# A change to a kernel

A Trainium2 kernel in raw Bass. Each change is traced through the code before it is run; then its result is given, and at the end why.

## The inputs

From the reference program:

~~~python
D_MODEL = 1024
BATCH = 1
SEQ = 512
DEPTH = 2
N_HEADS = 16
HEAD_DIM = 64
A_HEADS = 8
B_HEADS = 8
MOBA_BLOCK = 256
MOBA_TOPK = 3
MOBA_Q_CHUNK = 64
IDX_HEADS = 16
IDX_DIM = 64
DSA_TOPK_MAX = 256
DSA_Q_CHUNK = 128
DILATED_PATTERNS = ((128, 1), (512, 4), (2048, 16))
REL_BUCKETS = 32
REL_MAX_DIST = 128
D_FF = 2816
CONV_WIDTH = 3
RMS_EPS = 1e-6
DEPTH_2 = 1
CTX_LEN = 256
GRID_W = 64
BRANCH_WIDTH = 512
N_BRANCH = 3
A_KV_HEADS = 2
WINDOW = 128
B_KV_HEADS = 2
C_HEADS = 4
C_DK = 128
C_DV = 128
CHUNK = 64
BLOCK = 128
CONV_W = 3
ROPE_THETA = 10000.0
AXIS_ROPE_DIM = HEAD_DIM // 2
N_MOD = 6
EPS = 1e-6
NEG_BIG = -1e30
PROJ_SIZES = (A_HEADS * HEAD_DIM, A_KV_HEADS * HEAD_DIM, A_KV_HEADS * HEAD_DIM,
              B_HEADS * HEAD_DIM, B_KV_HEADS * HEAD_DIM, B_KV_HEADS * HEAD_DIM,
              C_HEADS * C_DK, C_HEADS * C_DK, C_HEADS * C_DK, C_HEADS * C_DV, C_HEADS * C_DV,
              N_BRANCH * D_MODEL)
PROJ_WIDTH = sum(PROJ_SIZES)
def setup_inputs(seed=0):
    out = dict(first_inputs(seed))
    for name, value in second_inputs(seed + 1).items():
        if name != "x":
            out[name + "_2"] = value
    return out
def setup_inputs(seed=0):
    import zlib
    import numpy as np
    out = dict(_drawn_inputs(seed))
    spreads = {}
    factors = {'idx_k_norm': 4.696,
     'attn_norm': 2.96,
     'final_norm': 2.809,
     'ctx_2': 4.4,
     'b_mod_2': 2.826,
     'norm_mix_2': 7.284,
     'norm_ffn_2': 9.971,
     'sink_a_2': 8.0,
     'qn_b_2': 8.0,
     'kn_b_2': 8.0,
     'gn_c_2': 8.0,
     'b_dw_2': 23.633}
    for name, (base, spread) in spreads.items():
        noise = np.random.default_rng([zlib.crc32(name.encode()), seed]).standard_normal(out[name].shape)
        drawn = base * np.exp(spread * noise) if base else spread * noise
        out[name] = jnp.asarray(drawn.astype(out[name].dtype))
    for name, factor in factors.items():
        out[name] = (out[name] * factor).astype(out[name].dtype)
    return out
~~~

## The kernel

This version passes the check below. Parts that the changes do not touch are left out, as marked.

~~~python
import math
from contextlib import ExitStack
import numpy as np
import concourse.bass as bass
from concourse import mybir
F = mybir.dt.float32
R = mybir.dt.float32r
U8 = mybir.dt.uint8
ALU = mybir.AluOpType
ACT = mybir.ActivationFunctionType
AX = mybir.AxisListType
S = 512
D = 1024
KD = 8
DFF = 2816
HALF = 11
CTX = 256
# ... lines 18 to 21 left out
TOEP = 640
# ... lines 23 to 38 left out
def weight_units():
# ... lines 40 to 53 left out
    out += [("wo1", m) for m in range(16)]
    block("up1", "dn1")
# ... lines 56 to 62 stand in the diff
            out.append(("win", 32 + 8 * n + m))
            out.append(("wbr", 8 * n + m))
# ... lines 65 to 67 left out
KTS = {"we": 8, "wi": 8, "wq1": 8, "win": 8, "wbr": 4, "wout": 8}
# ... lines 69 to 75 left out
    def up(self, step, by=1):
        self.n += by
        self.value[step] = self.n
        return self.sem, by
    def at(self, step):
        return self.sem, 0 if self.counting else self.value[step]
# ... lines 82 to 89 left out
        self.do, self.seen = do, {}
    def wait_ge(self, sem, value):
        if self.seen.get(id(sem), 0) < value:
            self.do.wait_ge(sem, value)
            self.seen[id(sem)] = value
def build(nc, t, out):
    ctx = ExitStack()
    with ctx:
        build_in(nc, t, out, ctx)
def build_in(nc, t, out, ctx):
    signals = []
    def signal(name):
        signals.append(Signal(ctx.enter_context(nc.semaphore(name))))
        return signals[-1]
    def several(name, n):
        return [signal(f"{name}{i}") for i in range(n)]
    base0 = (nc.sbuf_base + 63) // 64 * 64
    top = [base0]
    def sb(name, shape, dt=F, at=None):
        n = int(np.prod(shape[1:])) * (1 if dt == U8 else 4)
        n = (n + 63) // 64 * 64
        if at is None:
            off = top[0]
            top[0] += n
        else:
            off = at
        assert off + n <= nc.sbuf_usable_end, (name, off + n)
        return nc.alloc_sbuf_tensor_at(name, list(shape), dt, offset=off)
    psum = ctx.enter_context(nc.psum_tensor("psum", [128, 4096], F))
    ps = [psum[:, i * 1024:i * 1024 + 1024] for i in range(4)]
    bank = [psum[:, i * 512:i * 512 + 512] for i in range(8)]
# ... lines 121 to 140 left out
    sc1 = sb("sc1", [128, 64])
    sq = [sb(f"sq{i}", [128, S]) for i in range(2)]
    rs = sb("rs", [128, S])
    hf = [sb(f"hf{i}", [128, S]) for i in range(2)]
    eps_t = sb("eps_t", [128, 1])
    mn = sb("mn", [128, 16, 4])
    den = sb("den", [128, 16, 4])
    ssum = sb("ssum", [128, S])
# ... lines 149 to 192 left out
    mixed2 = sb("mixed2", [128, 8, S])
    yc_at = top[0]
# ... lines 195 to 201 left out
    aqT = sb("aqT", [128, 4, S])
    nothing = sb("nothing", [128, 1])
    top[0] = hc_at + 16384
    SP = sb("SP", [128, 2, 2, 769])
    PU_at = top[0]
    PU = sb("PU", [128, 12, 128])
    bqT = sb("bqT", [128, 4, S])
# ... lines 209 to 220 stand in the diff
    top[0] = hc_at + 16384
    uR = sb("uR", [128, 2, 128], R, at=tails[0])
# ... lines 223 to 245 left out
    def state(d, c):
        n_ = 4 * d + c
# ... lines 248 to 250 left out
    def C(name, a=0, b=None):
        lo, hi = CN[name]
        return cn[:, lo + a:(hi if b is None else lo + b)]
    def M(name, a=0, b=None):
        lo, hi = SM[name]
        return sm[:, lo + a:(hi if b is None else lo + b)]
    ident = C("ident")
    d_x, d_cn, d_sm = several("d_x", 4), signal("d_cn"), signal("d_sm")
# ... lines 259 to 265 stand in the diff
    rs_ln, rs_s, hf_s, hh_s, hs_s, hl_v, hl_p = (
        signal(x) for x in ("rs_ln", "rs_s", "hf_s", "hh_s", "hs_s", "hl_v", "hl_p"))
    tab, tab_v = signal("tab"), signal("tab_v")
    ik_sq, ik_mm, ik_ln, ik_rs, ik_k, ik_t, ik_w = (
        signal(x) for x in ("ik_sq", "ik_mm", "ik_ln", "ik_rs", "ik_k", "ik_t", "ik_w"))
    sc_mm, sc_rl, sc_acc, tk_s = signal("sc_mm"), signal("sc_rl"), signal("sc_acc"), signal("tk_s")
# ... lines 272 to 276 left out
    up_s, rt_mm, rt_c = signal("up_s"), signal("rt_mm"), signal("rt_c")
# ... lines 278 to 280 left out
    bl, rr_mm, rr_a = signal("bl"), signal("rr_mm"), signal("rr_a")
    rp_mm, rp_u, rp_c, rp_d = (signal(x) for x in ("rp_mm", "rp_u", "rp_c", "rp_d"))
    hn_s, hn_mm, hn_ln, hn_rs, hn_x = (signal(x) for x in ("hn_s", "hn_mm", "hn_ln", "hn_rs", "hn_x"))
    t6_mm, t6_c = signal("t6_mm"), signal("t6_c")
# ... lines 285 to 291 left out
        signal(x) for x in ("y_h", "y_lv", "y_lp", "m_g", "m_v", "m_p", "m_h", "m_l", "fin_s"))
    units = weight_units()
    at = {u: n for n, u in enumerate(units)}
# ... lines 295 to 302 left out
    def low_at(n):
        return w_lo.at(n)
    def sp_raw(sp, n):
        if n < len(units):
            if n >= NR:
                sp.wait_ge(*low_at(n - NR))
            sp.do.dma_start(flat_of(rawb, n), t[units[n][0]][units[n][1]]).then_inc(*d_raw[n % NR].up(n, 16))
    def ac_high(ac, n):
        if n < len(units):
            ac.wait_ge(*d_raw[n % NR].at(n))
            if n >= NH:
                ac.wait_ge(*gemm.at(n - NH))
            ac.do.activation(flat_of(wHb, n), flat_of(rawb, n), ACT.Copy).then_inc(*w_hi.up(n))
    def ve_low(ve, n):
        if n < len(units):
            ve.wait_ge(*w_hi.at(n))
            ve.do.tensor_tensor(flat_of(wLb, n), flat_of(rawb, n), flat_of(wHb, n).bitcast(F),
                                ALU.subtract).then_inc(*w_lo.up(n))
    def pe_steps(pe, n, parts, group):
        H, L, kt = tiles_of(wHb, n), tiles_of(wLb, n), size(n)[0]
        pe.wait_ge(*low_at(n))
        for k in range(kt):
            for high, low, o, ready in parts:
                ready(k)
                pe.do.matmul(o, H[:, k, :], high(k), start=k == 0, stop=False)
                pe.do.matmul(o, H[:, k, :], low(k), start=False, stop=False)
                ins = pe.do.matmul(o, L[:, k, :], high(k), start=False, stop=k == kt - 1)
            if k == kt - 1:
                ins.then_inc(*gemm.up(n))
            if k % group == group - 1:
                yield
    def pe_unit(pe, n, *parts):
        for _ in pe_steps(pe, n, parts, size(n)[0]):
            pass
# ... lines 337 to 342 left out
    def h_part(pe, z, o):
        high, low, ready = norm_ready(pe, z, (hH, hL))
        return high, low, o, ready
    def c_part(pe, o):
        high, low, ready = norm_ready(pe, "ctx", (hcH, hcL))
        return high, low, o, ready
    def ac_square(ac, z, k, x):
        dst = ssum if k == 0 else sq[k % 2]
# ... lines 351 to 365 left out
    def ac_scale(ac, z, n, to=rs):
        ac.wait_ge(*tot.at(z))
        ac.wait_ge(*eps_s.at(0))
        ac.do.activation(to[:, :n], bank[7][:, :n], ACT.Ln, scale=1.0 / D,
                         bias=eps_t[:, 0:1]).then_inc(*rs_ln.up(z))
        ac.wait_ge(*rs_ln.at(z))
        ac.do.activation(to[:, :n], to[:, :n], ACT.Exp, scale=-0.5).then_inc(*rs_s.up(z))
    def ve_norm(ve, z, n, src, gain, scale, dH, dL, ready, shift=None):
# ... lines 374 to 388 left out
    def ac_norm(ac, z, n, dH, shift=None):
# ... lines 390 to 399 left out
    def po_norm(po, z, n, dH, dL, shift=None):
# ... lines 401 to 423 left out
    def xt(k):
        return XT[:, k, :]
# ... lines 426 to 483 left out
        def __init__(self, layer, u, name, index, kind, c, half=0):
# ... lines 485 to 500 left out
        if x.kind in ("ki", "wi", "q", "k") or x.kind == "qi" and x.c % 2 == 0:
# ... lines 502 to 522 left out
    def follow(a, ticks, steps, index=None, keep=None):
        for what, n in layer_order(a):
# ... lines 525 to 722 left out
    def ac_index(ac, n):
        W = index_item(n)[2]
# ... lines 725 to 727 left out
        ac.do.activation(rl[:, n % 2, :, :W], ps[2 + n % 2].rearrange("p (u n) -> p u n", u=2)[:, :, :W], ACT.Relu,
                         scale=0.125).then_inc(*sc_rl.up(n))
# ... lines 730 to 763 left out
    def wide_parts(s, u):
        g, _, i = wide_at(s)
# ... lines 766 to 781 left out
    def v_rows(g, b):
        return (avR, bvR)[g][b // 3][:, b % 3, :]
    def pe_wide_turn(pe, s, n):
# ... lines 785 to 790 stand in the diff
            ins = pe.do.transpose(bank[5 + k % 2][:, e * 128:e * 128 + 128], SP[:, s % 2, u, c_:c_ + 128], ident)
        ins.then_inc(*at_t.up(("wide", s, n)))
    def pe_wide(pe):
        for s in range(wide_n + 2):
            if s < wide_n:
# ... lines 796 to 805 stand in the diff
                    blocks, at0, runs = wide_parts(s, u)
                    n_, r0 = sum(runs[:r]), 64 * u
                    w_, b, o = 128 * runs[r], blocks[n_], at0 + 128 * n_
                    if u == 0 and o >= 1536:
                        pe.wait_ge(*at_b.at(("wide", s)))
                    ins = pe.do.matmul(psum[:, o:o + w_], (aqT, bqT)[g][r0:r0 + 64, c, i * 128:i * 128 + 128],
# ... lines 812 to 815 left out
            if s >= 2:
                q = s - 2
                g, c, i = wide_at(q)
                if i == 0 and q:
# ... lines 820 to 825 stand in the diff
                for k in range(nb):
# ... lines 827 to 839 left out
    def ac_wide_turn(ac, s, n):
# ... lines 841 to 845 left out
        ac.do.activation(PU[:, 4 * n:4 * n + w_, :], bank[5 + k % 2][:, :128 * w_].rearrange("p (e n) -> p e n", n=128),
                         ACT.Copy).then_inc(*at_c.up(("wide", s, n)))
    def ac_wide(ac):
        for s in range(wide_n + 2):
            if s < wide_n:
                g, c, i = wide_at(s)
                lo, hi = g, 1 + wide_width(s)
                for u in range(2):
                    h = 8 * g + 2 * c + u
                    ac.wait_ge(*at_m.at(("wide", s, u)))
# ... lines 856 to 863 stand in the diff
            if 1 <= s <= wide_n:
                for n in range(2, len(wide_groups(s - 1))):
                    ac_wide_turn(ac, s - 1, n)
            if s >= 2 and (s - 2) % 4 == 3:
# ... lines 868 to 873 stand in the diff
        for s in range(wide_n + 2):
            if s < wide_n:
                g, c, i = wide_at(s)
                W = wide_width(s)
                ve.wait_ge(*at_s.at(("wide", s)))
                ve.wait_ge(*d_band.at(0))
# ... lines 880 to 883 left out
                for u in range(2):
# ... lines 885 to 888 left out
                    bias = nothing[:, 0:1].to_broadcast([128, W]) if g else band[:, 128:640] if i == 0 else band[:, 0:W]
                    o = wide_parts(s, u)[1]
                    ve.do.tensor_tensor_reduce(SP[:, s % 2, u, 1:1 + W], psum[:, o:o + W], bias, 1.0, BIG if g else sink,
                                               ALU.add, ALU.min, mn[:, h:h + 1, i]).then_inc(*at_m.up(("wide", s, u)))
            yield
            if s < wide_n:
                g, c, i = wide_at(s)
                W = wide_width(s)
# ... lines 897 to 904 left out
                    ve.do.tensor_scalar(p_, p_, den[:, h + u:h + u + 1, i], None, ALU.mult).then_inc(*at_p.up(("wide", s, u)))
# ... lines 906 to 912 stand in the diff
            self.key, self.layer, self.n = key, layer, 32
# ... lines 914 to 917 left out
    def pe_pairs(pe, a):
        for s in range(35):
            if s < 32:
                p, i = s // 4, s % 4
                W = 128 * (i + 1)
# ... lines 923 to 957 left out
    def ac_pairs(ac, a):
        for s in range(35):
            if s < 32:
                p, i = s // 4, s % 4
                W = 128 * (i + 1)
# ... lines 963 to 988 left out
    def ve_pairs(ve, a, bias):
        for s in range(35):
# ... lines 991 to 994 left out
            if s < 32:
                p, i = s // 4, s % 4
                W = 128 * (i + 1)
# ... lines 998 to 1021 left out
    def sp_toeplitz(sp, a, p):
        for h in (2 * p, 2 * p + 1):
# ... lines 1024 to 1032 left out
            src = bass.AP(t["toep"].tensor, (rows_of(a) + h) * TOEP, [[1, 128], [1, 512]])
# ... lines 1034 to 1043 left out
    def ve_toeplitz(ve, a):
        def bias(h, i, s, u):
# ... lines 1046 to 1051 left out
    def po_masked(po, a):
        steps = [s for s in range(32) if is_masked(a, s)]
        for k, s in enumerate(steps):
            i = s % 4
            W = 128 * (i + 1)
# ... lines 1057 to 1084 left out
    def po_squares(po, z, m, n=S):
# ... lines 1086 to 1120 left out
        src = bass.AP(t["cvec"].tensor, r_ * D, [[0, 128], [1, D]])
# ... lines 1122 to 1143 left out
        up, down, z = f"up{layer}", f"dn{layer}", normed[layer]
# ... lines 1145 to 1202 left out
    def pe_last_sums(pe):
        pe.wait_ge(*sg2.at(7))
        pe.do.matmul(bank[6], C("ones"), hf[0][:], start=False, stop=False)
        pe.wait_ge(*sg2.at("eps"))
        pe.do.matmul(bank[6], C("ones"), sq_eps[:], start=False, stop=True).then_inc(*rr_mm.up(0))
        pe.wait_ge(*sq_s.at(("end1", 7)))
        pe.do.matmul(bank[7], C("ones"), sq[1][:], start=False, stop=True).then_inc(*tot.up("end1"))
    def ffn2_banks(pe):
        pe.wait_ge(*m_v.at((7, 2)))
    def ac_ffn(ac, layer, shift=None):
        up, down, z = f"up{layer}", f"dn{layer}", normed[layer]
# ... lines 1214 to 1293 left out
    def ve_ffn(ve, layer, gain=None, shift=None, scale=None):
        up, down, z = f"up{layer}", f"dn{layer}", normed[layer]
# ... lines 1296 to 1307 left out
        for half in range(2):
            for j in range(HALF):
                n = half * HALF + j
                q = j % 2
                for what, u, b, dst in (("v", n, q, cv), ("g", 22 + n, 2 + q, cg_)):
# ... lines 1313 to 1321 left out
                    for i, (off, tap) in enumerate(taps):
                        w_ = M(cw, tap * 44 + u, tap * 44 + u + 1)
                        to, of = (d[:, off:], of_[:, :S - off]) if off > 0 else (d[:, :S + off], of_[:, -off:])
# ... lines 1325 to 1367 left out
            ve.do.scalar_tensor_tensor(gc, modT[:, 8:16, 1], 1.0, M("mix2"), ALU.add, ALU.mult).then_inc(*bl.up("gc"))
# ... lines 1369 to 1379 left out
    def po_ffn(po, layer, shift=None):
        up, down, z = f"up{layer}", f"dn{layer}", normed[layer]
# ... lines 1382 to 1401 left out
        up, down = f"up{layer}", f"dn{layer}"
# ... lines 1403 to 1420 left out
    def ffn0_done(lane):
        lane.wait_ge(*gemm.at(at["dn0", 15]))
        lane.wait_ge(*gl_s.at((0, 1, HALF - 1)))
        lane.wait_ge(*x_s.at((("dn0", 1), 7)))
# ... lines 1425 to 1428 left out
    def ready_x(ve, key):
        return lambda k: ve.wait_ge(*x_s.at((key, k)))
    def ffn1_done(lane):
        lane.wait_ge(*gemm.at(at["dn1", 15]))
        lane.wait_ge(*gl_s.at((1, 1, HALF - 1)))
        lane.wait_ge(*sq_s.at(("end1", 7)))
        lane.wait_ge(*ss_p.at(("end1", 5)))
        lane.wait_ge(*sgv.at(6))
        lane.wait_ge(*mod_last(47))
    gm, gc, gf = sc1[:, 8:16], sc1[:, 16:24], sc1[:, 24:32]
    def shift_x(k):
        return modT[:, k, 0:1]
# ... lines 1441 to 1495 stand in the diff
        ready(k)
        pe.do.matmul(o, H[:, k, :], high(k), start=k == 0, stop=False)
        pe.do.matmul(o, H[:, k, :], low(k), start=False, stop=False)
# ... lines 1499 to 1569 stand in the diff
        ins.then_inc(*t6_mm.up(key))
    def ve_turn6(ve, key, dst, b0, b1):
# ... lines 1572 to 1593 stand in the diff
        ac.wait_ge(*tot.at("end1"))
        ac.wait_ge(*eps_s.at(1))
        ac.do.activation(rr[:], bank[6], ACT.Ln, scale=1.0 / D, bias=sc1[:, 56:57]).then_inc(*rr_a.up(0))
        ac.wait_ge(*rr_a.at(0))
        ac.do.activation(rr[:], rr[:], ACT.Exp, scale=-0.5).then_inc(*rr_a.up(1))
# ... lines 1599 to 1632 stand in the diff
        ve.do.scalar_tensor_tensor(gf, modT[:, 32:40, 0], 1.0, M("ffn2"), ALU.add, ALU.mult).then_inc(*bl.up("gf"))
        ve.do.tensor_scalar(sc1[:, 32:33], M("qn"), -0.125, None, ALU.mult).then_inc(*bl.up("qn"))
        ve.wait_ge(*bl.at("gm"))
        ve.do.tensor_tensor(sc1[:, 48:56], gm, M("final"), ALU.mult).then_inc(*bl.up("gmf"))
        ve.do.tensor_scalar(sc1[:, 40:48], M("sink"), -1.0, None, ALU.mult).then_inc(*bl.up("sink"))
        ffn1_done(ve)
        ve_low(ve, at["dn1", 15] + 3)
        ve.wait_ge(*rr_a.at(1))
        ve.wait_ge(*bl.at("gmf"))
        def part_low(k):
            ve.wait_ge(*hh_s.at(("mix2", k)))
            ve.do.scalar_tensor_tensor(hL[:, k, :], hf[k % 2][:], shift_x(k), hH[:, k, :].bitcast(F), ALU.add,
                                       ALU.subtract).then_inc(*hl_v.up(("mix2", k)))
        for k in range(KD):
            ve.wait_ge(*x_s.at((("dn1", 1), k)))
            if k >= 2:
                ve.wait_ge(*hl_v.at(("mix2", k - 2)))
            ve.do.scalar_tensor_tensor(hf[k % 2][:], xt(k), sc1[:, 48 + k:49 + k], rr[:], ALU.mult,
                                       ALU.mult).then_inc(*hf_s.up(("mix2", k)))
# ... lines 1652 to 1709 stand in the diff
        lane.wait_ge(*at_p.at(("wide", wide_n - 1, 1)))
    both_d = [(h, d) for h in range(4) for d in range(2)]
    def turn_before(h, d):
        i = both_d.index((h, d))
# ... lines 1714 to 1717 left out
    def g_order():
        out_ = [("ticks", 0, 99), ("fa", 0, 0), ("fb", 0, 0)]
        for h in range(4):
            for d in range(2):
# ... lines 1722 to 1732 left out
                out_ += [("fa", *nxt)] if nxt else []
                out_ += [("use", h, d, 4), ("make", h, d, 6), ("ticks", h + 1, 1), ("use", h, d, 5), ("make", h, d, 7)]
                out_ += [("fb", *nxt)] if nxt else []
                out_ += [("ticks", h + 1, 1), ("use", h, d, 6), ("use", h, d, 7)]
            out_ += [("ticks", h + 1, 99), ("out", h)]
# ... lines 1738 to 1745 stand in the diff
        return every[i - 1] if i else None
# ... lines 1747 to 1767 stand in the diff
                    ac.wait_ge(*t6_mm.at(("h", h - 1)))
                elif h:
                    ac.wait_ge(*g_fv.at((h - 1, "fb".index(what), 1)))
                dst = {"f": zc[0], "b": zc[1], "v": vc}[what]
                ac.do.activation(dst[:, 0:S], bank[0], ACT.Copy).then_inc(*ev_a.up(n))
                ac.do.activation(dst[:, S:768], bank[1][:, :CTX], ACT.Copy).then_inc(*ev_a.up((n, "ctx")))
# ... lines 1774 to 1781 stand in the diff
    def ticks(gens, make, lane, h, n):
        if h not in gens:
            gens[h] = make(lane, h)
        for _ in range(n):
            next(gens[h], None)
    def z_done(lane, h, d):
        lane.wait_ge(*ev_a.at((at["win", (16, 20)[d] + h], "ctx")))
    def pe_recurrence(pe, gens):
        g_begin(pe)
        for x in order_g:
# ... lines 1792 to 1801 left out
            elif what == "v6":
                pe.wait_ge(*ev_a.at((at["win", 24 + h], "ctx")))
# ... lines 1804 to 1954 left out
        ve.do.tensor_copy(decR[:, :, :].rearrange("p a b -> p (a b)"), e4f).then_inc(*bl.up("dec"))
# ... lines 1956 to 2241 left out
        for n, _ in g_units(0):
# ... lines 2243 to 2255 left out
    blk = ctx.enter_context(nc.Block())
# ... lines 2257 to 2280 left out
    rot = np.zeros((128, 128), np.float32)
# ... lines 2282 to 2292 left out
        up = tt_ >= mid
# ... lines 2294 to 2320 left out
    band = np.zeros((128, 640), np.float32)
# ... lines 2322 to 2349 left out
    put("qn", np.tile(g["qn_b_2"].reshape(64), 2)[:, None])
    put("kn", np.tile(g["kn_b_2"].reshape(64), 2)[:, None])
# ... lines 2352 to 2378 left out
def kernel(**inputs):
# ... lines 2380 to 2385 left out
    t["toep"] = nc.dram_tensor("toep", (32, TOEP), F, kind="Internal").ap()
# ... lines 2387 to 2391 left out
~~~

## The check

Each version is built for the chip and then run in the instruction-level simulator with its race detector on. The run must end, and the outputs must be finite and agree with the reference within bounds. A version can fail by a data race, a semaphore race, a deadlock, NaN or inf, wrong values, a read of memory that it has not written, or a refusal by the build. The simulator fills memory that was never written with NaN and refuses most reads of bytes that still belong to an earlier tile.

## Change 1, to the kernel above

~~~diff
--- before.py
+++ after.py
@@ -56,7 +56,7 @@
     for n in [4, 5, 10, 11] + [0, 1, 2, 3] + [6, 7, 8, 9]:
         out.append(("win", n))
     for h in range(4):
-        for base in (16, 24, 12, 20, 28):
+        for base in (16, 24, 12, 20, 28) if h else (12, 16, 24, 20, 28):
             out.append(("win", base + h))
     for m in range(8):
         for n in range(3):
@@ -209,12 +209,14 @@
     akT, bkT = [sb(f"{x}kT", [128, 768], at=yc_at + 2048 + 3072 * i) for i, x in enumerate("ab")]
     avR, bvR = [[sb(f"{x}{i}", [128, 3, 128], at=tails[2 * (x == "bvR") + i]) for i in range(2)]
                 for x in ("avR", "bvR")]
-    ropes = sb("ropes", [128, 2, S], at=PU_at)
     band = sb("band", [128, 640])
+    ropes = [sb("rope0", [128, S], at=yc_at), sb("rope1", [128, S])]
     vtmp = [SP[:, 0, g, 0:768] for g in range(2)]
+    ktmp = [mixed2[:, g, :] for g in range(2)]
     qtmp = [mixed2[:, 4 + i, :] for i in range(4)]
     rr = ssum
-    rsh = sq[1]
+    hsq = {"kx": sq[0][:], "kc": ssum[:, 0:CTX], "q": sq[0][:]}
+    hrs = {"kx": sq[1][:], "kc": ssum[:, CTX:2 * CTX], "q": sq[1][:]}
     top[0] = mark4
     decR = sb("decR", [128, 2, 1024], R)
     assert top[0] <= hc_at
@@ -259,7 +261,8 @@
     d_raw = several("d_raw", NR)
     d_rel, d_oh, d_mrow, d_toep = signal("d_rel"), signal("d_oh"), signal("d_mrow"), signal("d_toep")
     d_tm, d_mod = several("d_tm", 4), several("d_mod", 4)
-    d_ctx, d_rope, d_band, d_dec, d_lm, d_out = (signal(f"d_{x}") for x in ("ctx", "rope", "band", "dec", "lm", "out"))
+    d_ctx, d_band, d_dec, d_lm, d_out = (signal(f"d_{x}") for x in ("ctx", "band", "dec", "lm", "out"))
+    d_rope = several("d_rope", 2)
     w_hi, w_lo, gemm = signal("w_hi"), signal("w_lo"), signal("gemm")
     ev_a, ev_v = signal("ev_a"), signal("ev_v")
     eps_s, x_s, sq_s, ss_v, ss_p, tot = (signal(x) for x in ("eps_s", "x_s", "sq_s", "ss_v", "ss_p", "tot"))
@@ -785,6 +788,8 @@
         k = wide_turns.index((s, n))
         if k >= 2:
             pe.wait_ge(*at_c.at(("wide", *wide_turns[k - 2])))
+        else:
+            pe.wait_ge(*rp_u.at((("k", 1), ("q", 0, 2))[k]))
         pe.wait_ge(*at_p.at(("wide", s, 1)))
         for e, (u, x) in enumerate(wide_groups(s)[n]):
             c_ = 1 + 128 * x
@@ -796,10 +801,14 @@
                 g, c, i = wide_at(s)
                 if s:
                     pe.wait_ge(*at_m.at(("wide", s - 1, 1)))
+                else:
+                    pe.wait_ge(*ev_a.at(unit2("q", 0, 2)))
+                    pe.wait_ge(*rp_u.at(("q", 0, 0)))
+                    pe.wait_ge(*rp_u.at(("q", 0, 1)))
                 pe.wait_ge(*rp_d.at(("q", g, c)))
                 pe.wait_ge(*rp_d.at(("k", g)))
                 if g:
-                    pe.wait_ge(*hn_x.at(("kc", 1)))
+                    pe.wait_ge(*hn_x.at("kc"))
                 else:
                     pe.wait_ge(*ev_a.at((at["win", 4], "ctx")))
                 for u, r in wide_issue(s):
@@ -820,6 +829,7 @@
                     pe.wait_ge(*at_fh.at(("wide", q // 4 - 1)))
                 pe.wait_ge(*t6_c.at((g, 0)))
                 pe.wait_ge(*t6_c.at((g, 1)))
+                pe.wait_ge(*rs_ln.at("end1"))
                 pe.wait_ge(*at_c.at(("wide", q, len(wide_groups(q)) - 1)))
                 parts = [wide_parts(q, u)[0] for u in range(2)]
                 nb = len(parts[0])
@@ -856,8 +866,6 @@
                     ac.do.activation(SP[:, s % 2, u, lo:hi], SP[:, s % 2, u, lo:hi], ACT.Exp, scale=-1.0,
                                      bias=mn[:, h:h + 1, i], accum_out=den[:, h:h + 1, i]).then_inc(*at_x.up(("wide", s, u)))
             if 1 <= s <= wide_n:
-                if s == 1:
-                    rotated(ac)
                 ac_wide_turn(ac, s - 1, 0)
                 ac_wide_turn(ac, s - 1, 1)
             yield
@@ -868,6 +876,9 @@
                 q = s - 2
                 g, c, _ = wide_at(q)
                 ac.wait_ge(*at_pv.at(("wide", q)))
+                for key in [("q", 1, i) for i in range(4)] if g else [("k", 0), ("k", 1)]:
+                    ac.wait_ge(*rp_mm.at(key))
+                    ac.wait_ge(*rp_c.at(key))
                 ac.do.activation(mixed2[:, 4 * g + c, :], bank[7], ACT.Copy).then_inc(*at_fh.up(("wide", q // 4)))
             yield
     def ve_wide(ve):
@@ -906,7 +917,7 @@
             yield
     def beside(steps, more):
         for n, _ in enumerate(steps):
-            if n % 2 == 0 and 2 <= n < 66:
+            for _ in range(3 if n < 2 else 1 if n < 32 or n < 56 and n % 2 == 0 else 0):
                 more()
     class Pairs:
         def __init__(self, key, layer):
@@ -1441,55 +1452,71 @@
     def shift_c(k):
         return modT[:, k, 1:2]
     front2 = [("k", 0, 0), ("v", 0, 0), ("k", 1, 0)]
-    def job_order():
-        out_ = [("front",)]
-        jobs = [[x, 1, 3 if x[0] == "k" and x[1] else 2] for x in front2]
-        def start(job, n):
-            for j in list(jobs):
-                out_.append(("part", *j[0], j[1]))
-                j[1] += 1
-                if j[1] == j[2]:
-                    jobs.remove(j)
-            if job is not None:
-                out_.append(("part", *job, 0))
-                jobs.append([job, 1, n])
-        out_.append(("unit", "v", 1, 0))
-        start(("v", 1, 0), 2)
-        for g in range(2):
-            for c in range(4):
-                out_.append(("unit", "q", g, c))
-                start(("q", g, c), 2 + g)
-                if g == 0 and c == 1:
-                    out_.append(("stream",))
-        while jobs:
-            start(None, 0)
-        return out_
-    order2 = job_order()
+    units2 = [("v", 1, 0)] + [("q", 0, c) for c in range(4)]
     def unit2(kind, g, c):
         return at["win", {"q": (0, 6)[g] + c, "k": (4, 10)[g], "v": (5, 11)[g]}[kind]]
-    def is_rope(kind, g, p):
-        return kind in "qk" and p == 1 + g
-    ropes2 = [(x[1], x[2], x[3]) for x in order2 if x[0] == "part" and is_rope(x[1], x[2], x[4])]
-    def rope_key(kind, g, c):
-        return ("k", g) if kind == "k" else ("q", g, c)
-    def rope_of(kind, g, c):
-        r = ropes2.index((kind, g, c))
-        if kind == "k":
-            return r, qtmp[g], (akT, bkT)[g][:, 0:S]
-        return r, qtmp[c], (aqT, bqT)[g][:, c, :]
-    norms2 = [x for k_, g, c in [(x[1], x[2], x[3]) for x in order2 if x[0] == "part" and x[2] == 1 and x[4] == 1]
-              if k_ != "v" for x in ([("kx", 1), ("kc", 1)] if k_ == "k" else [("q", 1, c)])]
-    def normed_head(key):
-        if key == ("kx", 1):
-            return qtmp[1], S, M("kn")
-        if key == ("kc", 1):
-            return bkT[:, S:], CTX, M("kn")
-        return qtmp[key[2]], S, sc1[:, 32:33]
-    def head_keys(kind, c):
-        return [("kx", 1), ("kc", 1)] if kind == "k" else [("q", 1, c)]
-    def banks2(kind, g, c):
-        return (c, None) if kind == "q" else (0, 1) if kind == "k" and g == 0 or kind == "v" and g else \
-            (2, 3) if kind == "v" else (4, 5)
+    ropes2 = {("k", 0): 6, ("q", 0, 0): 3, ("q", 0, 1): 4, ("k", 1): 5, ("q", 0, 2): 6, ("q", 0, 3): 1,
+              **{("q", 1, c): 1 for c in range(4)}}
+    def rope_before(key, n):
+        i = list(ropes2).index(key)
+        return list(ropes2)[i - n] if i >= n else None
+    def rope_temp(key):
+        return hf[list(ropes2).index(key) % 2]
+    def rope_source(lane, key):
+        if key[1] == 0:
+            lane.wait_ge(*ev_a.at(unit2(key[0], 0, key[2] if key[0] == "q" else 0)))
+        else:
+            lane.wait_ge(*hn_x.at("kx" if key[0] == "k" else key))
+        return ktmp[key[1]] if key[0] == "k" else qtmp[key[2]]
+    def rope_to(key):
+        return (akT, bkT)[key[1]][:, 0:S] if key[0] == "k" else (aqT, bqT)[key[1]][:, key[2], :]
+    def pe_rope(pe, key):
+        src = rope_source(pe, key)
+        pe.do.matmul(bank[ropes2[key]], C("rot"), src, start=True, stop=True).then_inc(*rp_mm.up(key))
+    def ve_rope(ve, key):
+        ve.wait_ge(*rp_mm.at(key))
+        ve.wait_ge(*d_rope[1].at(0))
+        if (p := rope_before(key, 2)) is not None:
+            ve.wait_ge(*rp_d.at(p))
+        else:
+            ve.wait_ge(*hl_v.at(("mix2", 6)))
+            ve.wait_ge(*hl_v.at(("mix2", 7)))
+        ve.do.tensor_tensor(rope_temp(key)[:], bank[ropes2[key]], ropes[1][:], ALU.mult).then_inc(*rp_u.up(key))
+    def po_rope(po, key):
+        src, dst = rope_source(po, key), rope_to(key)
+        po.wait_ge(*d_rope[0].at(0))
+        po.do.tensor_tensor(dst, src, ropes[0][:], ALU.mult).then_inc(*rp_c.up(key))
+        po.wait_ge(*rp_u.at(key))
+        po.wait_ge(*rp_c.at(key))
+        po.do.tensor_tensor(dst, dst, rope_temp(key)[:], ALU.add).then_inc(*rp_d.up(key))
+    def head_rows(key):
+        if key == "kx":
+            return ktmp[1], S, M("kn"), hsq[key], hrs[key], bank[2]
+        if key == "kc":
+            return bkT[:, S:], CTX, M("kn"), hsq[key], hrs[key], bank[3][:, :CTX]
+        return qtmp[key[2]], S, sc1[:, 32:33], hsq["q"], hrs["q"], bank[1]
+    def query_before(key):
+        return ("q", 1, key[2] - 1) if key[2] else "kx"
+    def ac_head_square(ac, key):
+        src, _, _, squares, _, _ = head_rows(key)
+        ac.do.activation(squares, src, ACT.Square).then_inc(*hn_s.up(key))
+    def pe_head_sum(pe, key):
+        _, _, _, squares, _, b = head_rows(key)
+        pe.wait_ge(*hn_s.at(key))
+        pe.do.matmul(b, C("blk"), squares, start=True, stop=True).then_inc(*hn_mm.up(key))
+    def ac_head_log(ac, key):
+        _, _, _, _, factor, b = head_rows(key)
+        ac.wait_ge(*hn_mm.at(key))
+        ac.do.activation(factor, b, ACT.Ln, scale=1.0 / 64, bias=eps_t[:, 0:1]).then_inc(*hn_ln.up(key))
+    def ac_head_factor(ac, key):
+        factor = head_rows(key)[4]
+        ac.wait_ge(*hn_ln.at(key))
+        ac.do.activation(factor, factor, ACT.Exp, scale=-0.5).then_inc(*hn_rs.up(key))
+    def ve_head(ve, key):
+        src, _, gain, _, factor, _ = head_rows(key)
+        ve.wait_ge(*hn_rs.at(key))
+        ve.wait_ge(*bl.at("qn"))
+        ve.do.scalar_tensor_tensor(src, src, gain, factor, ALU.mult, ALU.mult).then_inc(*hn_x.up(key))
     def pe_tile(pe, n, part, k, last=False):
         high, low, o, ready = part
         H, L = tiles_of(wHb, n), tiles_of(wLb, n)
@@ -1499,71 +1526,6 @@
         ins = pe.do.matmul(o, L[:, k, :], high(k), start=False, stop=k == KD - 1)
         if last:
             ins.then_inc(*gemm.up(n))
-    def pe_block2(pe):
-        read = {}
-        ns = [unit2(*x) for x in front2]
-        banks = [banks2(*x) for x in front2]
-        pe.wait_ge(*up_s.at((1, 21, "g")))
-        for i, n in enumerate(ns):
-            pe.wait_ge(*low_at(n))
-            if i == 2:
-                pe.wait_ge(*x_s.at((("dn1", 1), 7)))
-            for k in range(KD):
-                pe_tile(pe, n, c_part(pe, bank[banks[i][1]][:, :CTX]), k)
-            if i == 0:
-                pe_last_sums(pe)
-        for slot in range(KD + 4):
-            for i, n in enumerate(ns):
-                if 0 <= slot - 2 * i < KD:
-                    k = slot - 2 * i
-                    pe_tile(pe, n, h_part(pe, "mix2", bank[banks[i][0]]), k, k == KD - 1)
-        for n, (b, b1) in zip(ns, banks):
-            read[b], read[b1] = ev_a.at(n), ev_a.at((n, "ctx"))
-        for x in order2:
-            if x[0] in ("front", "stream"):
-                continue
-            if x[0] == "unit":
-                _, kind, g, c = x
-                n, (b, b1) = unit2(kind, g, c), banks2(kind, g, c)
-                for y in (b, b1):
-                    if y in read:
-                        pe.wait_ge(*read[y])
-                if b1 is None:
-                    pe_unit(pe, n, h_part(pe, "mix2", bank[b]))
-                else:
-                    pe_unit(pe, n, h_part(pe, "mix2", bank[b]), c_part(pe, bank[b1][:, :CTX]))
-                    read[b1] = ev_a.at((n, "ctx"))
-                read[b] = ev_a.at(n)
-            elif x[1] == "v" and x[4] == 1:
-                g = x[2]
-                pe.wait_ge(*ev_a.at((unit2("v", g, 0), "ctx")))
-                for y in (4, 5):
-                    if y in read:
-                        pe.wait_ge(*read[y])
-                pe_turn6(pe, g, vtmp[g], 4, 5)
-                read[4], read[5] = t6_c.at((g, 0)), t6_c.at((g, 1))
-            elif is_rope(x[1], x[2], x[4]):
-                r, src, _ = rope_of(*x[1:4])
-                key = rope_key(*x[1:4])
-                b = 4 + r % 2
-                if b in read:
-                    pe.wait_ge(*read[b])
-                if x[2] == 0:
-                    pe.wait_ge(*ev_a.at(unit2(*x[1:4])))
-                else:
-                    pe.wait_ge(*hn_x.at(head_keys(x[1], x[3])[0]))
-                pe.do.matmul(bank[b], C("rot"), src, start=True, stop=True).then_inc(*rp_mm.up(key))
-                read[b] = rp_u.at(key)
-            elif x[2] == 1 and x[4] == 1:
-                for key in head_keys(x[1], x[3]):
-                    i, n_ = norms2.index(key), normed_head(key)[1]
-                    pe.wait_ge(*(hn_ln.at(norms2[i - 1]) if i else rr_a.at(0)))
-                    pe.wait_ge(*hn_s.at(key))
-                    pe.do.matmul(bank[6][:, :n_], C("blk"), sq[0][:, :n_], start=True, stop=True).then_inc(*hn_mm.up(key))
-        pe.wait_ge(*ev_a.at(unit2("q", 1, 3)))
-        pe.wait_ge(*rp_u.at(rope_key(*ropes2[-1])))
-        pe.wait_ge(*hn_ln.at(norms2[-1]))
-        pe.wait_ge(*rs_ln.at("end1"))
     def pe_turn6(pe, key, src, b0, b1):
         for c in range(6):
             ins = pe.do.transpose(b128((b0, b1)[c // 3], c % 3), src[:, c * 128:c * 128 + 128], ident)
@@ -1572,22 +1534,71 @@
         ve.wait_ge(*t6_mm.at(key))
         ve.do.tensor_copy(dst[0], b3(bank[b0][:, 0:384], 3)).then_inc(*t6_c.up((key, 0)))
         ve.do.tensor_copy(dst[1], b3(bank[b1][:, 0:384], 3)).then_inc(*t6_c.up((key, 1)))
+    def pe_block2(pe):
+        ns = [unit2(*x) for x in front2]
+        pe.wait_ge(*up_s.at((1, 21, "g")))
+        for i, n in enumerate(ns):
+            pe.wait_ge(*low_at(n))
+            if i == 2:
+                pe.wait_ge(*x_s.at((("dn1", 1), 7)))
+            for k in range(KD):
+                pe_tile(pe, n, c_part(pe, bank[2 * i + 1][:, :CTX]), k)
+            if i == 0:
+                pe_last_sums(pe)
+        for slot in range(KD + 4):
+            for i, n in enumerate(ns):
+                if 0 <= slot - 2 * i < KD:
+                    k = slot - 2 * i
+                    pe_tile(pe, n, h_part(pe, "mix2", bank[2 * i]), k, k == KD - 1)
+        pe.wait_ge(*ev_a.at((ns[0], "ctx")))
+        for k, _ in enumerate(pe_steps(pe, unit2("v", 1, 0), [h_part(pe, "mix2", bank[0]), c_part(pe, bank[1][:, :CTX])], 1)):
+            if k == 2:
+                pe.wait_ge(*rr_a.at(0))
+                pe_rope(pe, ("k", 0))
+            elif k == 4:
+                pe.wait_ge(*ev_a.at((ns[2], "ctx")))
+                pe_turn6(pe, 0, vtmp[0], 4, 5)
+            elif k == 6:
+                pe_head_sum(pe, "kx")
+                pe_head_sum(pe, "kc")
+        pe.wait_ge(*rp_u.at(("k", 0)))
+        for k, _ in enumerate(pe_steps(pe, unit2("q", 0, 0), [h_part(pe, "mix2", bank[6])], 1)):
+            if k == 3:
+                pe.wait_ge(*ev_a.at((unit2("v", 1, 0), "ctx")))
+                pe.wait_ge(*t6_c.at((0, 1)))
+                pe_turn6(pe, 1, vtmp[1], 4, 5)
+        for k, _ in enumerate(pe_steps(pe, unit2("q", 0, 1), [h_part(pe, "mix2", bank[0])], 1)):
+            if k == 6:
+                pe.wait_ge(*hn_ln.at("kc"))
+                pe_rope(pe, ("q", 0, 0))
+        pe.wait_ge(*hn_ln.at("kx"))
+        for k, _ in enumerate(pe_steps(pe, unit2("q", 0, 2), [h_part(pe, "mix2", bank[2])], 1)):
+            if k == 3:
+                pe.wait_ge(*t6_c.at((1, 1)))
+                pe_rope(pe, ("q", 0, 1))
+            elif k == 6:
+                pe_rope(pe, ("k", 1))
+        for k, _ in enumerate(pe_steps(pe, unit2("q", 0, 3), [h_part(pe, "mix2", bank[1])], 1)):
+            if k == 3:
+                pe.wait_ge(*ev_a.at(unit2("q", 0, 0)))
+                pe_rope(pe, ("q", 0, 2))
     def ac_evict2(ac, kind, g, c):
-        n, (b, b1) = unit2(kind, g, c), banks2(kind, g, c)
+        n = unit2(kind, g, c)
+        b = {("k", 0): 0, ("v", 0): 2, ("k", 1): 4, ("v", 1): 0}[kind, g]
         ac.wait_ge(*gemm.at(n))
         if kind == "v":
             ac.wait_ge(*hl_v.at(("ctx", 7)))
-            ac.do.activation(vtmp[g][:, 0:S], bank[b], ACT.Copy).then_inc(*ev_a.up(n))
-            ac.do.activation(vtmp[g][:, S:768], bank[b1][:, :CTX], ACT.Copy).then_inc(*ev_a.up((n, "ctx")))
-            return
-        i = g if kind == "k" else c
-        users = [y for y in ropes2 if (y[1] if y[0] == "k" else y[2]) == i]
-        if (u := users.index((kind, g, c))):
-            ac.wait_ge(*rp_mm.at(rope_key(*users[u - 1])))
-            ac.wait_ge(*rp_c.at(rope_key(*users[u - 1])))
-        ac.do.activation(qtmp[i], bank[b], ACT.Copy, scale=(-0.125, 1.0)[g] if kind == "q" else 1.0).then_inc(*ev_a.up(n))
-        if kind == "k":
-            ac.do.activation((akT, bkT)[g][:, S:], bank[b1][:, :CTX], ACT.Copy).then_inc(*ev_a.up((n, "ctx")))
+        to = vtmp[g][:, 0:S] if kind == "v" else ktmp[g]
+        to_ctx = vtmp[g][:, S:768] if kind == "v" else (akT, bkT)[g][:, S:]
+        ac.do.activation(to, bank[b], ACT.Copy).then_inc(*ev_a.up(n))
+        ac.do.activation(to_ctx, bank[b + 1][:, :CTX], ACT.Copy).then_inc(*ev_a.up((n, "ctx")))
+    def ac_query(ac, g, c, b):
+        n = unit2("q", g, c)
+        ac.wait_ge(*gemm.at(n))
+        if g:
+            ac.wait_ge(*rp_mm.at(("q", 0, c)))
+            ac.wait_ge(*rp_c.at(("q", 0, c)))
+        ac.do.activation(qtmp[c], bank[b], ACT.Copy, scale=(-0.125, 1.0)[g]).then_inc(*ev_a.up(n))
     def ac_block2(ac):
         ffn1_done(ac)
         ac.wait_ge(*rr_mm.at(0))
@@ -1599,34 +1610,25 @@
         for k in range(KD):
             ac.wait_ge(*hf_s.at(("mix2", k)))
             ac.do.activation(hH[:, k, :], hf[k % 2][:], ACT.Identity, bias=shift_x(k)).then_inc(*hh_s.up(("mix2", k)))
-        for x in order2:
-            if x[0] == "front":
-                for y in front2:
-                    ac_evict2(ac, *y)
-                    ac_high(ac, unit2(*y) + 3)
-            elif x[0] == "stream":
-                ac_scale(ac, "end1", S)
-            elif x[0] == "unit":
-                ac_high(ac, unit2(*x[1:4]) + 3)
-            elif x[4] == 0:
-                ac_evict2(ac, *x[1:4])
-            elif x[1] != "v" and x[2] == 1 and x[4] == 1:
-                for key in head_keys(x[1], x[3]):
-                    i = norms2.index(key)
-                    src, n_, _ = normed_head(key)
-                    ac.wait_ge(*ev_a.at((unit2("k", 1, 0), "ctx") if key == ("kc", 1) else unit2(*x[1:4])))
-                    ac.wait_ge(*(hn_mm.at(norms2[i - 1]) if i else tot.at("end1")))
-                    ac.do.activation(sq[0][:, :n_], src, ACT.Square).then_inc(*hn_s.up(key))
-                    ac.wait_ge(*hn_mm.at(key))
-                    if i:
-                        ac.wait_ge(*hn_x.at(norms2[i - 1]))
-                    ac.do.activation(rsh[:, :n_], bank[6][:, :n_], ACT.Ln, scale=1.0 / 64,
-                                     bias=eps_t[:, 0:1]).then_inc(*hn_ln.up(key))
-                    ac.wait_ge(*hn_ln.at(key))
-                    ac.do.activation(rsh[:, :n_], rsh[:, :n_], ACT.Exp, scale=-0.5).then_inc(*hn_rs.up(key))
-    def rotated(lane):
-        lane.wait_ge(*rp_mm.at(rope_key(*ropes2[-1])))
-        lane.wait_ge(*rp_c.at(rope_key(*ropes2[-1])))
+        for y in front2:
+            ac_evict2(ac, *y)
+            ac_high(ac, unit2(*y) + 3)
+        ac.wait_ge(*ev_a.at(unit2("k", 1, 0)))
+        ac_head_square(ac, "kx")
+        ac.wait_ge(*ev_a.at((unit2("k", 1, 0), "ctx")))
+        ac_head_square(ac, "kc")
+        ac_evict2(ac, "v", 1, 0)
+        ac_high(ac, unit2("v", 1, 0) + 3)
+        ac.do.activation(rs[:], bank[7], ACT.Ln, scale=1.0 / D, bias=eps_t[:, 0:1]).then_inc(*rs_ln.up("end1"))
+        ac_head_log(ac, "kx")
+        ac_head_log(ac, "kc")
+        ac.wait_ge(*rs_ln.at("end1"))
+        ac_head_factor(ac, "kx")
+        ac_head_factor(ac, "kc")
+        ac.do.activation(rs[:], rs[:], ACT.Exp, scale=-0.5).then_inc(*rs_s.up("end1"))
+        for c in range(4):
+            ac_query(ac, 0, c, (6, 0, 2, 1)[c])
+            ac_high(ac, unit2("q", 0, c) + 3)
     def ve_block2(ve):
         ve.wait_ge(*mod_last(47))
         ve.do.scalar_tensor_tensor(gm, modT[:, 8:16, 0], 1.0, M("mix2"), ALU.add, ALU.mult).then_inc(*bl.up("gm"))
@@ -1652,58 +1654,95 @@
             if k:
                 part_low(k - 1)
         part_low(KD - 1)
-        for x in order2:
-            if x[0] == "front":
-                for y in front2:
-                    ve_low(ve, unit2(*y) + 3)
-            elif x[0] == "stream":
-                ve.wait_ge(*rs_s.at("end1"))
-                for k in range(KD):
-                    ve.do.scalar_tensor_tensor(xt(k), xt(k), M("final", k, k + 1), rs[:], ALU.mult,
-                                               ALU.mult).then_inc(*x_s.up(("fin1", k)))
-            elif x[0] == "unit":
-                ve_low(ve, unit2(*x[1:4]) + 3)
-            elif x[1] == "v":
-                if x[4] == 1:
-                    ve_turn6(ve, x[2], [y[:, :, :] for y in (avR, bvR)[x[2]]], 4, 5)
-            elif is_rope(x[1], x[2], x[4]):
-                r = ropes2.index(tuple(x[1:4]))
-                key = rope_key(*x[1:4])
-                ve.wait_ge(*rp_mm.at(key))
-                ve.wait_ge(*d_rope.at(0))
-                if r >= 2:
-                    ve.wait_ge(*rp_d.at(rope_key(*ropes2[r - 2])))
-                ve.do.tensor_tensor(hf[r % 2][:], bank[4 + r % 2], ropes[:, 1, :], ALU.mult).then_inc(*rp_u.up(key))
-            elif x[2] == 1 and x[4] == 1:
-                for key in head_keys(x[1], x[3]):
-                    src, n_, gain = normed_head(key)
-                    ve.wait_ge(*hn_rs.at(key))
-                    ve.do.scalar_tensor_tensor(src, src, gain, rsh[:, :n_], ALU.mult, ALU.mult).then_inc(*hn_x.up(key))
+        for y in front2:
+            ve_low(ve, unit2(*y) + 3)
+        ve_rope(ve, ("k", 0))
+        ve_turn6(ve, 0, [y[:, :, :] for y in avR], 4, 5)
+        ve_low(ve, unit2("v", 1, 0) + 3)
+        ve_turn6(ve, 1, [y[:, :, :] for y in bvR], 4, 5)
+        ve_low(ve, unit2("q", 0, 0) + 3)
+        ve_rope(ve, ("q", 0, 0))
+        ve_low(ve, unit2("q", 0, 1) + 3)
+        ve_head(ve, "kx")
+        ve_head(ve, "kc")
+        ve_stream(ve, 0, 3)
+        ve_rope(ve, ("q", 0, 1))
+        ve_rope(ve, ("k", 1))
+        ve_low(ve, unit2("q", 0, 2) + 3)
+        ve_stream(ve, 3, 6)
+        ve_rope(ve, ("q", 0, 2))
+        ve_low(ve, unit2("q", 0, 3) + 3)
+        ve_stream(ve, 6, 8)
+    def ve_stream(ve, a, b):
+        ve.wait_ge(*rs_s.at("end1"))
+        for k in range(a, b):
+            ve.do.scalar_tensor_tensor(xt(k), xt(k), M("final", k, k + 1), rs[:], ALU.mult,
+                                       ALU.mult).then_inc(*x_s.up(("fin1", k)))
     def po_block2(po):
         ffn1_done(po)
-        for x in order2:
-            if x[0] == "part" and is_rope(x[1], x[2], x[4]):
-                r, src, dst = rope_of(*x[1:4])
-                key = rope_key(*x[1:4])
-                if x[2] == 0:
-                    po.wait_ge(*ev_a.at(unit2(*x[1:4])))
-                else:
-                    po.wait_ge(*hn_x.at(head_keys(x[1], x[3])[0]))
-                po.wait_ge(*d_rope.at(0))
-                po.do.tensor_tensor(dst, src, ropes[:, 0, :], ALU.mult).then_inc(*rp_c.up(key))
-                po.wait_ge(*rp_u.at(key))
-                po.wait_ge(*rp_c.at(key))
-                po.do.tensor_tensor(dst, dst, hf[r % 2][:], ALU.add).then_inc(*rp_d.up(key))
+        for key in ropes2:
+            po_rope(po, key)
     def sp_block2(sp):
         ffn1_done(sp)
-        sp.do.dma_start(ropes[:], t["ropes"]).then_inc(*d_rope.up(0, 16))
+        sp.wait_ge(*hl_v.at(("ctx", 7)))
+        sp.do.dma_start(ropes[0][:], t["ropes"][:, 0, :]).then_inc(*d_rope[0].up(0, 16))
+        sp.do.dma_start(ropes[1][:], t["ropes"][:, 1, :]).then_inc(*d_rope[1].up(0, 16))
         sp.do.dma_start(band[:], t["band"]).then_inc(*d_band.up(0, 16))
-        for x in order2:
-            if x[0] == "front":
-                for y in front2:
-                    sp_raw(sp, unit2(*y) + 6)
-            elif x[0] == "unit":
-                sp_raw(sp, unit2(*x[1:4]) + 6)
+        for y in front2 + units2:
+            sp_raw(sp, unit2(*y) + 6)
+        for c in range(4):
+            sp_raw(sp, unit2("q", 1, c) + 6)
+    def pe_queries(pe):
+        pe.wait_ge(*ev_a.at(unit2("q", 0, 1)))
+        for c in range(4):
+            if c:
+                pe.wait_ge(*ev_a.at(unit2("q", 1, c - 1)))
+            for i, _ in enumerate(pe_steps(pe, unit2("q", 1, c), [h_part(pe, "mix2", bank[0])], 2)):
+                if c == 0 and i == 1:
+                    pe.wait_ge(*ev_a.at(unit2("q", 0, 3)))
+                    pe_rope(pe, ("q", 0, 3))
+                elif c:
+                    pe_query_tick(pe, c - 1, i)
+                yield
+    def pe_query_tick(pe, c, i):
+        if i == 1:
+            pe.wait_ge(*rp_u.at(rope_before(("q", 1, c), 1)))
+            pe_head_sum(pe, ("q", 1, c))
+        elif i == 3:
+            pe.wait_ge(*hn_ln.at(("q", 1, c)))
+            pe_rope(pe, ("q", 1, c))
+    def ac_queries(ac):
+        for c in range(4):
+            for i in range(4):
+                if i == 3:
+                    ac_query(ac, 1, c, 0)
+                    ac_high(ac, unit2("q", 1, c) + 3)
+                    ac.wait_ge(*ev_a.at(unit2("q", 1, c)))
+                    ac.wait_ge(*hn_mm.at(query_before(("q", 1, c))))
+                    ac_head_square(ac, ("q", 1, c))
+                elif c:
+                    ac_query_tick(ac, c - 1, i)
+                yield
+    def ac_query_tick(ac, c, i):
+        if i == 1:
+            ac.wait_ge(*hn_x.at(query_before(("q", 1, c))))
+            ac_head_log(ac, ("q", 1, c))
+            ac_head_factor(ac, ("q", 1, c))
+    def ve_queries(ve):
+        for c in range(4):
+            for i in range(4):
+                if c == 0 and i == 1:
+                    ve_rope(ve, ("q", 0, 3))
+                elif c:
+                    ve_query_tick(ve, c - 1, i)
+                if i == 3:
+                    ve_low(ve, unit2("q", 1, c) + 3)
+                yield
+    def ve_query_tick(ve, c, i):
+        if i == 2:
+            ve_head(ve, ("q", 1, c))
+        elif i == 3:
+            ve_rope(ve, ("q", 1, c))
     def g_begin(lane):
         lane.wait_ge(*at_pv.at(("wide", wide_n - 1)))
         lane.wait_ge(*at_fh.at(("wide", wide_n // 4 - 1)))
@@ -1738,8 +1777,8 @@
         return out_ + [("tail", 3, 0)]
     order_g = g_order()
     def g_units(h):
-        return [(at["win", 16 + h], "f"), (at["win", 24 + h], "v"), (at["win", 12 + h], "q"), (at["win", 20 + h], "b"),
-                (at["win", 28 + h], "s")]
+        f, v, q, b, s = [(at["win", n + h], x) for n, x in ((16, "f"), (24, "v"), (12, "q"), (20, "b"), (28, "s"))]
+        return [f, v, q, b, s] if h else [q, f, v, b, s]
     def g_unit_before(n):
         every = [x for h in range(4) for x in g_units(h)]
         i = [x[0] for x in every].index(n)
@@ -1747,21 +1786,35 @@
     def g_read(n, what):
         return ev_a.at(n if what in "qs" else (n, "ctx"))
     def pe_heads(pe, h):
+        if h == 0:
+            yield from pe_queries(pe)
+            pe.wait_ge(*ev_a.at(unit2("q", 1, 3)))
         for n, what in g_units(h) if h < 4 else ():
             if (p := g_unit_before(n)) is not None:
                 pe.wait_ge(*g_read(*p))
+            if what == "f" and h == 0:
+                pe.wait_ge(*rp_u.at(("q", 1, 3)))
             if what in "qs":
-                yield from pe_steps(pe, n, [h_part(pe, "mix2", bank[0])], 2)
+                for i, _ in enumerate(pe_steps(pe, n, [h_part(pe, "mix2", bank[0])], 2)):
+                    if what == "q" and h == 0:
+                        pe_query_tick(pe, 3, i)
+                    yield
             else:
                 yield from pe_steps(pe, n, [h_part(pe, "mix2", bank[0]), c_part(pe, bank[1][:, :CTX])], 1)
     def ac_heads(ac, h):
+        if h == 0:
+            yield from ac_queries(ac)
         for n, what in g_units(h) if h < 4 else ():
             for k in range(3 if what in "qs" else 7):
+                if what == "q" and h == 0:
+                    ac_query_tick(ac, 3, k)
                 yield
             ac.wait_ge(*gemm.at(n))
             if what in "qs":
                 if what == "q" and h >= 2:
                     ac.wait_ge(*g_o.at(h - 2))
+                elif what == "s" and h == 0:
+                    ac.wait_ge(*rp_c.at(("q", 1, 3)))
                 ac.do.activation(qts[h % 2][:] if what == "q" else yc[:, h, :], bank[0], ACT.Silu).then_inc(*ev_a.up(n))
             else:
                 if h and what == "v":
@@ -1774,8 +1827,12 @@
             ac_high(ac, n + 3)
             yield
     def ve_heads(ve, h):
+        if h == 0:
+            yield from ve_queries(ve)
         for n, what in g_units(h) if h < 4 else ():
             for k in range(4 if what in "qs" else 8):
+                if what == "q" and h == 0:
+                    ve_query_tick(ve, 3, k)
                 if k == (3 if what in "qs" else 7):
                     ve_low(ve, n + 3)
                 yield
~~~

### Trace

1. Hunks in order.
   - `weight_units` puts `win` 12 first for h=0.
   - The layout splits `ropes` into `rope0` at `yc_at` and a new `rope1` after `band`. It adds `ktmp` on `mixed2` 0-1, and `hsq`/`hrs` over `sq` and `ssum`.
   - `d_rope` becomes two semaphores.
   - The wide lanes get new first-use waits for banks 2-7. `rotated` goes, and writes to `mixed2` get new waits.
   - `beside` gets a new tick schedule.
   - Block 2 is rewritten by hand on all five lanes, with group-1 queries moved into `pe_queries`, `ac_queries` and `ve_queries`.
   - `g_units(0)` becomes q, f, v, b, s, and the heads of h=0 start with the queries.

2. Weight order. `unit2` gives k0, v0, k1, v1, q00-q03, q10-q13 as consecutive units n0 to n0+11, then `win` 12, 16, 24, 20, 28. `g_units(0)` returns `[q, f, v, b, s]`, the same order. Each lane walks it at +3 (high, low) or +6 (raw): `front2 + units2` is 8 units and `unit2("q", 1, c) + 6` is 4 more. None is skipped or repeated.

3. Space. `rope0` is 2048 bytes at `yc_at`, and `akT` starts at `yc_at + 2048`, so they touch without overlap. `rope1` adds 2048 bytes past `band`. What lies there is in left-out lines, so no total can be formed. A later writer of `rope0`'s bytes is `yc[:, 0, :]` (assuming yc starts at `yc_at`), the "s" unit of h=0. It waits `rp_c.at(("q", 1, 3))`, the last pool read of `ropes[0]`.

4. PSUM in `pe_block2`, bank by bank.
   - Bank 0: k0, v1 after `ev_a.at((ns[0], "ctx"))`, q01 after the v1 context eviction waited in q00, queries after `ev_a` of q01.
   - Bank 1: k0 context, v1 context, q03, then rope q03 after its `ev_a`.
   - Banks 2 and 3: v0, then the sums of kx and kc, issued after the wait on k1's context eviction, which ACT issues after v0's. Then q02 (after `hn_ln` kx) and rope q00 (after `hn_ln` kc).
   - Banks 4 and 5: k1, turn 0, turn 1 after `t6_c.at((0, 1))`, then ropes q01 and k1 after `t6_c.at((1, 1))`.
   - Bank 6: `rr_a.at(0)`, rope k0, q00 after `rp_u`, rope q02 after `ev_a` of q00.
   No interleaved `start=True` falls in a bank with an open group: v1 holds 0/1 while 6, 4/5 and 2/3 are used; q02 holds 2 while 4 and 5 are used; q03 holds 1 while 6 is used. The Trainium skill says a second first matmul in an open group's bank and quadrant would lose its partial sum; that is avoided.

5. Handover to wide. s=0 waits q02's eviction, `rp_u` q00 and q01: the last users of banks 2, 3, 4. The first two turns wait `rp_u` of k1 (bank 5) and q02 (bank 6). The product in bank 7 waits `rs_ln.at("end1")`. Queries own banks 0 and 1. The exact score banks stand in left-out lines, but the waits agree with 2-4.

6. Is the Ln of bank 7 ordered without `ac_scale`'s waits? ACT already executed `tot.at("end1")` and `eps_s.at(1)` in `ac_block2`. The Exp on `rs` waits `rs_ln`. Both read-after-writes are covered.

7. Does `ac_head_square("kc")` destroy `rr`, since both are `ssum`? VE's reads of `rr` end with `hf_s` of mix2 7, which ACT waited for in the loop of `hH`. For `sq[0]` and `sq[1]`, PE's last sums precede k1's groups in PE program order. The Trainium skill states matmuls complete in program order, so `gemm` of k1 covers them. For queries, squares wait `hn_mm` of the previous key and the log waits its `hn_x`, so neither `sq[0]` nor `sq[1]` is overwritten early.

8. Rope temporaries. Order is k0, q00, q01, k1, q02, q03, q10-q13 on PE, VE and Pool alike, so each single-engine semaphore counts in key order. `hf[i % 2]` waits `rp_d` of the key two before; the first two wait `hl_v` of mix2 6 and 7. Sources: k1 and q1c wait `hn_x`; the others `ev_a`. Pool waits `rp_u` and `rp_c` before its add. Pool touches SBUF only.

9. VE against PE and ACT for a cycle.
   - `ve_rope(k0)` needs PE's v1 unit at k=2, whose low weights n0+3 precede it.
   - `ve_low` n0+6 needs ACT after v1, whose last tiles need only `hn_s`, issued earlier.
   - PE's q02 at k=6 needs `hn_x` kx. VE issues `ve_head` after `ve_low` n0+8, which needs ACT after q01's gemm. PE is past q01. No cycle.
   - `ve_low` n0+9 needs q02 complete, and VE's ropes q01 and k1 come before it. `ve_low` n0+10 needs q03 complete, with rope q02 before it.

10. Tick counts. The shown wide generators of ACT and VE yield twice per s, so n counts half steps. `beside` gives 6 ticks at n<2, 30 for n=2..31, 12 for even n in 32..55: 48. Queries take 16, and h=0 heads take 4+8+8+8+4=32: 48, equal. From n=2, tick t falls after half t-4 up to tick 35.

11. First, middle and last query.
   - Tick 1: PE and VE rope q03; ACT evicted q03 in block 2.
   - Tick 3 (after half 1): PE ends q10, ACT evicts and squares, VE lowers n0+11.
   - Tick 5: PE sums q10 after `rp_u` q03 and `hn_s`, and ACT takes log and factor.
   - Tick 6: VE scales. Tick 7: PE ropes q10, VE follows. VE's half 2 needs PE's half 2, which follows PE's tick 5 and needs nothing from VE beyond half 1. This closes.
   - Last: sum at tick 17, scale at 18, rope at 19, i.e. half 15 or s=7. PE's f unit at tick 20 waits `rp_u.at(("q", 1, 3))` before using bank 1. Group 1 starts near s=16, well later.

12. `mixed2`. Wide writes rows 0-3 from s=5 on, after `rp_mm` and `rp_c` of k0 and k1. Rows 4-7 come in group 1, after all four q1 ropes. A query eviction into `qtmp[c]` waits rope q0c on PE and Pool. What shared rows 0-1 before is left out; `gemm` of k0 follows every context tile of the `front2` units and `ffn1_done`.

13. The removed `rotated(ac)` protected `PU` while it held `ropes`. That overlay is gone, so the wait is no longer needed. `ropes[0]` loads after `hl_v.at(("ctx", 7))`, and Pool and VE each wait their own `d_rope`.

14. Remaining: `qts[0]` is written earlier (half 15 instead of about 40). Its address is left out, so nothing can be settled there. `hn_x` "kc" and wide's wait agree on the new name. No printed line still uses `rsh`, `order2` or `banks2`.

15. Weighing. No printed line shows a race, a cycle or a wrong bank. The residual risk is layout: `rope1`'s extra 2048 bytes and the earlier `qts[0]`. The riskiest new access is PE's rope and head sum in bank 1 beside the query gemm, closed by `rp_u.at(rope_before(...))` and `hn_ln`. The forecast is a pass.

Verdict before the run: it passes the check (chance of passing: 82 in 100).

### Result

The version passed the check. It also gave the right result on a Trainium2 chip.

## Why change 1 passed

A near version failed with a semaphore race:

~~~text
SemaphoreRace: Pool (I-21700) waits for semaphore $122 d_rope >= 16, which can be met by SP (I-777) (incremented it to 16) and also by SP (I-778) (incremented it to 32): on hardware the wait may pass after either.
~~~

From that version to this one:

~~~diff
--- before.py
+++ after.py
@@ -262,5 +262,6 @@
     d_rel, d_oh, d_mrow, d_toep = signal("d_rel"), signal("d_oh"), signal("d_mrow"), signal("d_toep")
     d_tm, d_mod = several("d_tm", 4), several("d_mod", 4)
-    d_ctx, d_rope, d_band, d_dec, d_lm, d_out = (signal(f"d_{x}") for x in ("ctx", "rope", "band", "dec", "lm", "out"))
+    d_ctx, d_band, d_dec, d_lm, d_out = (signal(f"d_{x}") for x in ("ctx", "band", "dec", "lm", "out"))
+    d_rope = several("d_rope", 2)
     w_hi, w_lo, gemm = signal("w_hi"), signal("w_lo"), signal("gemm")
     ev_a, ev_v = signal("ev_a"), signal("ev_v")
@@ -1475,5 +1476,5 @@
     def ve_rope(ve, key):
         ve.wait_ge(*rp_mm.at(key))
-        ve.wait_ge(*d_rope.at(1))
+        ve.wait_ge(*d_rope[1].at(0))
         if (p := rope_before(key, 2)) is not None:
             ve.wait_ge(*rp_d.at(p))
@@ -1484,5 +1485,5 @@
     def po_rope(po, key):
         src, dst = rope_source(po, key), rope_to(key)
-        po.wait_ge(*d_rope.at(0))
+        po.wait_ge(*d_rope[0].at(0))
         po.do.tensor_tensor(dst, src, ropes[0][:], ALU.mult).then_inc(*rp_c.up(key))
         po.wait_ge(*rp_u.at(key))
@@ -1685,6 +1686,6 @@
         ffn1_done(sp)
         sp.wait_ge(*hl_v.at(("ctx", 7)))
-        sp.do.dma_start(ropes[0][:], t["ropes"][:, 0, :]).then_inc(*d_rope.up(0, 16))
-        sp.do.dma_start(ropes[1][:], t["ropes"][:, 1, :]).then_inc(*d_rope.up(1, 16))
+        sp.do.dma_start(ropes[0][:], t["ropes"][:, 0, :]).then_inc(*d_rope[0].up(0, 16))
+        sp.do.dma_start(ropes[1][:], t["ropes"][:, 1, :]).then_inc(*d_rope[1].up(0, 16))
         sp.do.dma_start(band[:], t["band"]).then_inc(*d_band.up(0, 16))
         for y in front2 + units2:
~~~

The change splits one rope load into two DMAs, `ropes[0]` for Pool's multiply and `ropes[1]` for VectorE's. The near version broke at the semaphore. `d_rope = several("d_rope", 2)` keeps it right: each load increments its own semaphore, `.then_inc(*d_rope[0].up(0, 16))` and `.then_inc(*d_rope[1].up(0, 16))`, and each reader waits on the one for its table.

The near version put both loads on one `d_rope`, at 16 and 32. Pool's `po.wait_ge(*d_rope.at(0))`, a wait for 16, could then be met by SP (I-777) or by SP (I-778); the message names both. The message says that the wait may pass after either load, and the DMA skill page gives the reason: a DMA's +16 is made of separate engine completions, DMAs from one queue need not complete in order, and two in flight on one semaphore can let a wait pass before the first has landed. On a chip Pool could then have multiplied by a partly loaded `ropes[0]` (not run). VectorE's wait for 32, the full sum, was not the one reported.

In the kernel before the change a single DMA filled `ropes` on a single `d_rope`, so no second increment existed.

The trace in hindsight. The forecast was right. Step 13 is the deciding one: "Pool and VE each wait their own `d_rope`". It gives the fact but not the reason, that two loads in flight on one semaphore would let Pool's wait pass early. Step 15 ranks bank 1 as the riskiest access instead, and passes over this point.

The counts hold: 48 ticks offered by `beside` (6 + 30 + 12), 16 for the queries plus 32 for the heads; Steps 3, 5, 12 and 14 rested on left-out lines: what follows `band` and whether yc starts at `yc_at`, the score banks, earlier users of `mixed2`, and the address of `qts[0]`. The pass on simulator and chip settles those doubts for this version.

To carry over. When one load is split into several DMAs that are in flight together, check that each load whose reader waits on it alone has its own semaphore; a wait for the first 16 on a shared one can be met by the later DMA.
